# A change to a kernel

A Trainium2 kernel in Tile. Each change is traced through the code before it is run; then its result is given, and at the end why.

## The inputs

From the reference program:

~~~python
D_MODEL = 1024
BATCH = 1
SEQ = 1024
DEPTH = 1
MLA_HEADS = 8
MLA_Q_RANK = 384
MLA_KV_RANK = 256
MLA_NOPE = 64
MLA_ROPE = 32
MLA_V = 64
MLA_WIDTH = MLA_HEADS * MLA_V
ROPE_THETA = 10000.0
Q_BLOCK = 128
GLA_HEADS = 4
GLA_HEAD_K = 64
GLA_HEAD_V = 128
GLA_DK = GLA_HEADS * GLA_HEAD_K
GLA_DV = GLA_HEADS * GLA_HEAD_V
GLA_GATE_RANK = 16
GLA_GATE_NORMALIZER = 16.0
GLA_CHUNK = 64
PLE_DIM = 256
EPS = 1e-6
IN_SPLITS = (
    MLA_Q_RANK,
    MLA_KV_RANK,
    MLA_ROPE,
    MLA_WIDTH,
    GLA_DK,
    GLA_DK,
    GLA_DV,
    GLA_GATE_RANK,
    GLA_DV,
    D_MODEL,
    D_MODEL,
)
IN_WIDTH = sum(IN_SPLITS)
kernel_name = 'hybrid_mla_gla_gated_merge_ple'
_drawn_inputs = setup_inputs
def setup_inputs(seed: int = 0) -> dict:
    key = jax.random.key(seed)
    ks = jax.random.split(key, 24)
    f32 = jnp.float32
    def w(k, shape, fan_in):
        return jax.random.normal(k, shape, f32) * (fan_in ** -0.5)
    def gain(k, shape):
        return 1.0 + 0.02 * jax.random.normal(k, shape, f32)
    x = jax.random.normal(ks[0], (BATCH, SEQ, D_MODEL), f32)
    p = jax.random.normal(ks[1], (DEPTH, BATCH, SEQ, PLE_DIM), f32)
    offs = jax.random.randint(ks[2], (BATCH, 1), 0, 4096, dtype=jnp.int32)
    positions = offs + jnp.arange(SEQ, dtype=jnp.int32)[None, :]
    return {
        'x': x,
        'p': p,
        'positions': positions,
        'norm_in_g': gain(ks[3], (DEPTH, D_MODEL)),
        'w_in': w(ks[4], (DEPTH, D_MODEL, IN_WIDTH), D_MODEL),
        'q_norm_g': gain(ks[5], (DEPTH, MLA_Q_RANK)),
        'w_uq': w(ks[6], (DEPTH, MLA_Q_RANK, MLA_HEADS * (MLA_NOPE + MLA_ROPE)), MLA_Q_RANK),
        'kv_norm_g': gain(ks[7], (DEPTH, MLA_KV_RANK)),
        'w_ukv': w(ks[8], (DEPTH, MLA_KV_RANK, MLA_HEADS * (MLA_NOPE + MLA_V)), MLA_KV_RANK),
        'w_gk_up': w(ks[9], (DEPTH, GLA_GATE_RANK, GLA_DK), GLA_GATE_RANK),
        'b_gk': 0.1 * jax.random.normal(ks[10], (DEPTH, GLA_DK), f32),
        'gla_norm_g': gain(ks[11], (DEPTH, GLA_HEAD_V)),
        'w_mla_br': w(ks[12], (DEPTH, MLA_WIDTH, D_MODEL), MLA_WIDTH),
        'w_gla_br': w(ks[13], (DEPTH, GLA_DV, D_MODEL), GLA_DV),
        'w_out': w(ks[14], (DEPTH, D_MODEL, D_MODEL), D_MODEL),
        'w_ple': w(ks[15], (DEPTH, PLE_DIM, D_MODEL), PLE_DIM),
        'ple_norm_g': gain(ks[16], (DEPTH, D_MODEL)),
        'ple_gate_norm_g': gain(ks[17], (DEPTH, D_MODEL)),
        'w_ple_gate': w(ks[18], (DEPTH, D_MODEL, D_MODEL), D_MODEL),
        'final_norm_g': gain(ks[19], (D_MODEL,)),
    }
def setup_inputs(seed=0):
    import zlib
    import numpy as np
    out = dict(_drawn_inputs(seed))
    spreads = {}
    factors = {'norm_in_g': 4.885,
     'q_norm_g': 8.0,
     'kv_norm_g': 8.0,
     'b_gk': 4.464,
     'gla_norm_g': 29.001,
     'ple_norm_g': 50.168,
     'ple_gate_norm_g': 64.0,
     'final_norm_g': 8.024}
    for name, (base, spread) in spreads.items():
        noise = np.random.default_rng([zlib.crc32(name.encode()), seed]).standard_normal(out[name].shape)
        drawn = base * np.exp(spread * noise) if base else spread * noise
        out[name] = __import__('jax').numpy.asarray(drawn.astype(out[name].dtype))
    for name, factor in factors.items():
        out[name] = (out[name] * factor).astype(out[name].dtype)
    return out
~~~

## The kernel

This version passes the check below. Parts that the changes do not touch are left out, as marked.

~~~python
import math
import numpy as np
import concourse.bass as bass
import concourse.tile as tile
from concourse import mybir
F32 = mybir.dt.float32
F32R = mybir.dt.float32r
I32 = mybir.dt.int32
AF = mybir.ActivationFunctionType
ALU = mybir.AluOpType
PSUM = bass.MemoryType.PSUM
DRAM = bass.MemoryType.DRAM
P = 128
S = 1024
D = 1024
HALF = 512
EPS = 1e-6
HEADS = 8
SCALE = (64 + 32) ** -0.5
NSLOT = 35
NMORE = 4
NTMP = 6
NG = 6
V_IN, V_Q, V_KV, V_BGK, V_GLA, V_PLE, V_PG, V_FIN = 0, 8, 11, 13, 15, 16, 24, 32
NVEC = 40
C_ID, C_GM, C_CM, C_RST, C_FREQ, C_SGN = 0, 128, 256, 1280, 1792, 1793
NCST = 1795
MAGIC = 12582912.0
TWO_PI = 2.0 * math.pi
def _pieces(v):
    a = np.float64(v)
    out = []
    for _ in range(2):
        m, e = math.frexp(a)
        p = math.ldexp(round(math.ldexp(m, 12)), e - 12)
        out.append(p)
        a = a - p
    out.append(float(np.float32(a)))
    return out
def hybrid_kernel(tc, a, out):
    nc = tc.nc
    from contextlib import ExitStack
    with ExitStack() as ctx:
        sp = ctx.enter_context(tc.tile_pool(name="slots", bufs=1))
        cp = ctx.enter_context(tc.tile_pool(name="cst", bufs=1))
        tp = ctx.enter_context(tc.tile_pool(name="tmp", bufs=NTMP))
        sm = ctx.enter_context(tc.tile_pool(name="small", bufs=4))
        dr = ctx.enter_context(tc.tile_pool(name="scratch", bufs=1, space=DRAM))
# ... lines 49 to 52 left out
        def uid(name):
            count[0] += 1
            return f"{name}_{count[0]}"
        def alloc(dt=F32, name="t"):
            i = free.pop(0)
            t = pools[i >= NSLOT].tile([P, S], dt, tag=f"s{i}", name=uid(name))
            held[id(t)] = (i, t)
            return t
        def drop(*ts):
            for t in ts:
                if id(t) in held:
                    i, _ = held.pop(id(t))
                    free.append(i)
        def big(dt, name):
            return sp.tile([P, 8 * S], dt, tag="big", name=name)
        def t2(name, dt=F32):
            return tp.tile([P, HALF], dt, tag="t2", name=uid(name))
        def small(name, w, dt=F32, bufs=4):
            return sm.tile([P, w], dt, tag=f"{name}{w}", name=uid(name), bufs=bufs)
        def f(t):
            return t.bitcast(F32)
        def hs(h):
            return slice(h * HALF, (h + 1) * HALF)
        ident = cp.tile([P, P], F32, name="ident")
        ones = cp.tile([P, P], F32, name="ones")
        wm0 = cp.tile([P, NVEC + 128], F32, name="wm0")
        vec = wm0[:, 0:NVEC]
        fs = cp.tile([P, 3], F32, name="fs")
        rx = cp.tile([P, 8], F32, name="rx")
        nc.gpsimd.memset(ones, 1.0)
        ones_r = cp.tile([P, P], F32R, name="ones_r")
        nc.scalar.activation(ones_r, ones, AF.Copy)
        warm = cp.tile([P, 1], F32, name="warm")
        nc.scalar.activation(warm, ones[:, 0:1], AF.Exp)
        def col(c):
            return vec[:, c : c + 1]
        def psum_pool(tags, ps):
            def get(tag, name="ps"):
                w, bufs = tags[tag]
                return ps.tile([P, w], F32, tag=tag, name=uid(name), bufs=bufs)
            return get
        def split(dst_hi, dst_lo, src, eng=None):
            nc.scalar.activation(dst_hi, src, AF.Copy)
            (eng or nc.vector).tensor_tensor(dst_lo, src, f(dst_hi), op=ALU.subtract)
        def split_gain(dst_hi, dst_lo, src, g):
            nc.scalar.activation(dst_hi, src, AF.Copy, scale=g)
            nc.vector.scalar_tensor_tensor(dst_lo, src, g, f(dst_hi), op0=ALU.mult, op1=ALU.subtract)
        def load_w(src, w, eng=None):
            raw = alloc(F32, "wr")
            nc.sync.dma_start(raw[:, :w], src)
            hi = alloc(F32R, "wh")
            lo = hi[:, HALF:S] if w <= HALF else alloc(F32R, "wl")
            split(hi[:, :w], lo[:, :w], raw[:, :w], eng)
            drop(raw)
            return hi, lo
        def mm3(ps, lh, ll, rh, rl, first, last):
            nc.tensor.matmul(ps, lh, rh, start=first, stop=False)
            nc.tensor.matmul(ps, lh, rl, start=False, stop=False)
            nc.tensor.matmul(ps, ll, rh, start=False, stop=last)
        def bank(get, hi, lo, w, c0, kts, xh, xl, h, evict, tag="d"):
            ps = get(tag, "d")
            n = len(kts)
            for i, kt in enumerate(kts):
                c = slice(c0 + kt * w, c0 + kt * w + w)
                mm3(ps[:w], hi[:, c], lo[:, c], xh[kt][:, hs(h)], xl[kt][:, hs(h)], i == 0, i == n - 1)
            evict(h, ps)
        def stream(get, jobs, xh, xl, primed=None, ahead=1, order=None):
            order = order or [(n, h) for n in range(len(jobs)) for h in range(2)]
            ws, todo = {}, list(dict.fromkeys(n for n, _ in order))
            if primed:
                ws[todo.pop(0)] = primed
            def fetch():
                if todo:
                    n = todo.pop(0)
                    ws[n] = load_w(jobs[n][0], jobs[n][1] * jobs[n][2])
            while len(ws) < ahead:
                fetch()
            yield
            left = dict.fromkeys(range(len(jobs)), 2)
            for n, h in order:
                src, w, nk, evict = jobs[n]
                if left[n] == 2:
                    fetch()
                bank(get, *ws[n], w, 0, range(nk), xh, xl, h, evict)
                left[n] -= 1
                if not left[n]:
                    drop(*ws.pop(n))
                yield
        def newton(dst, ss, n, w):
            v = small("nv", w)
            nc.vector.tensor_scalar(v, ss, 1.0 / n, EPS, op0=ALU.mult, op1=ALU.add)
            yi = small("ny", w, I32)
            nc.vector.tensor_scalar(yi, v.bitcast(I32), 1, None, op0=ALU.logical_shift_right)
            nc.vector.tensor_scalar(yi, yi, -1, 1597463007, op0=ALU.mult, op1=ALU.add)
            y = yi.bitcast(F32)
            for it in range(3):
                t = small("nt", w)
                nc.vector.tensor_tensor(t, y, y, op=ALU.mult)
                nc.vector.scalar_tensor_tensor(t, t, -0.5, v, op0=ALU.mult, op1=ALU.mult)
                o = dst if it == 2 else small("nz", w)
                nc.vector.scalar_tensor_tensor(o, t, 1.5, y, op0=ALU.add, op1=ALU.mult)
                y = o
        def newton1(dst, s1, s2, n):
            v = small("mv", 1)
            nc.vector.tensor_scalar(v, s1, s2, 0.5 / n, op0=ALU.add, op1=ALU.mult)
            yi = small("my", 1, I32)
            nc.vector.tensor_scalar(yi, v.bitcast(I32), 1, None, op0=ALU.logical_shift_right)
            nc.vector.tensor_scalar(yi, yi, -1, 1593268703 - 2**31, op0=ALU.mult, op1=ALU.add)
            y = yi.bitcast(F32)
            for it in range(3):
                t = small("mt", 1)
                nc.vector.tensor_scalar(t, y, y, v, op0=ALU.mult, op1=ALU.mult)
                o = dst if it == 2 else small("mz", 1)
                nc.vector.tensor_scalar(o, t, 1.5, y, op0=ALU.subtract, op1=ALU.mult)
                y = o
        def rstd_rows(get, tag, acc, n, r):
            pr = get(tag, "ss")
            for tb in range(8):
                nc.tensor.matmul(pr[:, tb : tb + 1], acc[:, tb * P : (tb + 1) * P], ones[:, 0:1], start=True, stop=True)
            newton(r, pr[:, :8], n, 8)
        def rstd_parts(r):
            rh, rl = small("rh", 8, F32R, bufs=2), small("rl", 8, bufs=2)
            nc.scalar.activation(rh, r, AF.Copy)
            nc.vector.tensor_tensor(rl, r, f(rh), op=ALU.subtract)
            return f(rh), rl
        def rstd_bcast(get, tag, parts, h):
            pb = get(tag, "rb")[:, :HALF]
            for i, r in enumerate(parts):
                dg = t2("dg", F32R)
                nc.vector.tensor_tensor(
                    dg.rearrange("p (t c) -> p t c", c=P),
                    ident.unsqueeze(1).to_broadcast([P, 4, P]),
                    r[:, 4 * h : 4 * h + 4].unsqueeze(2).to_broadcast([P, 4, P]),
                    op=ALU.mult,
                )
                nc.tensor.matmul(pb, ones_r, dg, start=i == 0, stop=i == 1)
            return pb
        d_e = [dr.tile([P, S], F32, name=f"d_e{m}") for m in range(8)]
        d_gm = [dr.tile([P, S], F32, name=f"d_gm{m}") for m in range(4)]
        d_ta = [dr.tile([P, S], F32, name=f"d_ta{m}") for m in range(8)]
        d_tb = [dr.tile([P, S], F32, name=f"d_tb{m}") for m in range(8)]
        d_rc = [dr.tile([1, HALF], F32, name=f"d_rc{n}") for n in range(16)]
        d_rq = [[dr.tile([P, S], F32, name=f"d_rq{g}{y}") for y in range(2)] for g in range(2)]
        d_zb = [dr.tile([P, S], F32, name=f"d_zb{m}") for m in range(8)]
        W_GQ, W_GK, W_GG, W_GM, W_MA, W_CQ, W_CKV, W_MB = 0, 2, 4, 8, 12, 20, 23, 25
        def job(i, evict):
            return (a["w_in"][i * P : (i + 1) * P, :], P, 8, evict)
# ... lines 200 to 203 left out
        gk = [gqkv[:, (2 + t) * S : (3 + t) * S] for t in range(2)]
        def vtok(tb):
            return gqkv[:, 4 * S + tb * HALF : 4 * S + (tb + 1) * HALF]
        with tc.tile_pool(name="ps0", bufs=1, space=PSUM) as ps0:
            get = psum_pool({"d": (HALF, 6), "u": (HALF, 2)}, ps0)
            def ev_misc(h, ps):
                nc.vector.tensor_tensor(kr[:, hs(h)], ps, rb[:, hs(h)], op=ALU.mult)
            def ev_q(t):
                def ev(h, ps):
                    nc.vector.scalar_tensor_tensor(gq[t][:, hs(h)], ps, 0.125, rb[:, hs(h)], op0=ALU.mult, op1=ALU.mult)
                return ev
            def ev_k(t):
                def ev(h, ps):
                    nc.vector.tensor_tensor(gk[t][:, hs(h)], ps, rb[:, hs(h)], op=ALU.mult)
                return ev
# ... lines 219 to 221 left out
            for _ in range(4):
                nc.tensor.matmul(pw.rearrange("p (t c) -> p t c", c=P), ones_r, ones_r.unsqueeze(1).to_broadcast([P, 4, P]), start=True, stop=True)
            nc.sync.dma_start(wm0, a["w_misc"][:, 0 : NVEC + 128])
            xh, xl, xT = [], [], []
            acc = [alloc(F32, "xacc"), alloc(F32, "xacc")]
            first = stream(get, jobs, xh, xl)
            for k in range(8):
                t = alloc(F32, "xT")
                if k == 0:
# ... lines 231 to 235 left out
                    split(w0[0][:, 0:128], w0[1][:, 0:128], wm0[:, NVEC : NVEC + 128])
                else:
                    nc.sync.dma_start(t, a["xT"][k * P : (k + 1) * P, :])
                xh.append(alloc(F32R, f"xh{k}"))
                xl.append(alloc(F32R, f"xl{k}"))
                if k == 0:
# ... lines 242 to 244 left out
                    drop(wr)
                else:
                    split_gain(xh[k], xl[k], t, col(V_IN + k))
                xT.append(t)
# ... lines 249 to 252 left out
            for k in range(8):
                if k < 2:
                    nc.scalar.activation(acc[k], xT[k], AF.Square)
                else:
                    nc.scalar.activation(xT[k], xT[k], AF.Square)
                    eng = nc.gpsimd if k % 2 == 0 else nc.vector
                    eng.tensor_tensor(acc[k % 2], acc[k % 2], xT[k], op=ALU.add)
            nc.vector.tensor_tensor(acc[0], acc[0], acc[1], op=ALU.add)
            drop(*xT)
            rstd_rows(get, "u", acc[0], D, rx)
            drop(*acc)
            parts = rstd_parts(rx)
            for h in range(2):
                pb = rstd_bcast(get, "u", parts, h)
                nc.scalar.activation(rb[:, hs(h)], pb, AF.Copy)
            for h in range(2):
                bank(get, *w0, P, 0, range(8), xh, xl, h, ev_misc)
            drop(*w0)
            for _ in first:
# ... lines 272 to 279 left out
            split(up_h, up_l, up)
            for r, part in enumerate((up_h, up_l, up_h, up_l)):
                nc.sync.dma_start(f(wgk[16 * r : 16 * r + 16]), f(part[16 * r : 16 * r + 16]))
            gci = alloc(I32, "gci")
            nc.sync.dma_start(gci[:, :HALF], a["cmask"])
            gm16 = f(gci[:, HALF : HALF + P])
            nc.sync.dma_start(gm16, a["cst"][:, C_GM : C_GM + P])
            glow = alloc(F32R, "glow")
            nc.scalar.activation(glow[64:128], kr[64:128], AF.Copy)
            nc.vector.tensor_tensor(glow[96:128], kr[96:128], f(glow[96:128]), op=ALU.subtract)
            bt = [alloc(F32, f"b{t}") for t in range(2)]
            order = [(h, t) for h in range(2) for t in range(2)]
            ms = {}
            for h, t in order:
                pz = get("u", "z")
                e_, ms[h, t] = bt[t][:, hs(h)], t2("zm")
                nc.tensor.matmul(pz, wgk[:, t * P : (t + 1) * P], glow[64:128, hs(h)], start=True, stop=True)
                nc.scalar.activation(e_, pz, AF.Abs, bias=col(V_BGK + t))
                nc.vector.tensor_scalar(ms[h, t], pz, col(V_BGK + t), 0.0, op0=ALU.add, op1=ALU.min)
            for t in range(2):
                nc.scalar.activation(bt[t], bt[t], AF.Exp, scale=-1.0)
            for t in range(2):
                nc.scalar.activation(bt[t], bt[t], AF.Ln, bias=1.0)
            for h, t in order:
                m_ = ms[h, t]
                nc.vector.tensor_tensor(m_, m_, bt[t][:, hs(h)], op=ALU.subtract)
                nc.vector.tensor_tensor_scan(bt[t][:, hs(h)], rst, m_, 0.0, op0=ALU.mult, op1=ALU.add)
            drop(glow, gcst, wg)
            cs = [alloc(F32, "cs") for _ in range(2)]
            def rope_tables():
                nc.sync.dma_start(fs, a["cst"][:, C_FREQ : C_FREQ + 3])
# ... lines 311 to 314 left out
                drop(posi)
                nc.vector.tensor_scalar(ang, ang, fs[:, 0:1], None, op0=ALU.mult)
                kk = alloc(F32, "kk")
                for step in (2048.0, 1.0):
                    yield
                    nc.vector.tensor_scalar(kk, ang, 1.0 / (TWO_PI * step), MAGIC, op0=ALU.mult, op1=ALU.add)
                    nc.vector.tensor_scalar(kk, kk, MAGIC, None, op0=ALU.subtract)
                    for c in _pieces(TWO_PI * step):
                        yield
                        nc.vector.scalar_tensor_tensor(ang, kk, -c, ang, op0=ALU.mult, op1=ALU.add)
                pi_f = 3.1415925
                nc.vector.tensor_scalar(ang, ang, pi_f, -pi_f, op0=ALU.min, op1=ALU.max)
                nc.scalar.activation(cs[0], ang, AF.Sin, scale=0.5)
                nc.scalar.activation(cs[1], ang, AF.Sin, scale=fs[:, 1:2])
                nc.scalar.activation(kk[32:64], ang[32:64], AF.Sin, scale=fs[32:64, 2:3])
                nc.vector.tensor_tensor(cs[0], cs[0], cs[0], op=ALU.mult)
                yield
                nc.vector.tensor_scalar(cs[0], cs[0], -2.0, 1.0, op0=ALU.mult, op1=ALU.add)
                nc.vector.tensor_tensor(kr[0:32], kr[0:32], cs[0][0:32], op=ALU.mult)
                nc.vector.tensor_tensor(kk[0:32], kr[32:64], kk[32:64], op=ALU.mult)
                yield
                nc.vector.tensor_tensor(kr[0:32], kr[0:32], kk[0:32], op=ALU.add)
                split(krt[0:32], krt[32:64], kr[0:32])
                nc.scalar.activation(krt[64:96], f(krt[0:32]), AF.Copy, scale=0.5)
                nc.scalar.activation(krt[96:128], f(krt[32:64]), AF.Copy, scale=0.5)
                drop(ang, kk, kr)
                yield
            krt = alloc(F32R, "krt")
            rope = rope_tables()
            wv += [load_w(a["w_gv"][:, j * S : (j + 1) * S], S) for j in range(2, 4)]
            for tb in range(8):
                ps = get("d", "gv")
                for kt in range(8):
                    hi, lo = wv[kt // 2]
                    c = slice((kt % 2) * HALF, (kt % 2 + 1) * HALF)
                    xs = slice(tb * P, (tb + 1) * P)
                    mm3(ps, xh[kt][:, xs], xl[kt][:, xs], hi[:, c], lo[:, c], kt == 0, kt == 7)
                nc.scalar.activation(vtok(tb), ps, AF.Copy, scale=rx[:, tb : tb + 1])
                for _ in range(2):
                    next(rope, None)
            for hi, lo in wv:
                drop(hi, lo)
        with tc.tile_pool(name="psG", bufs=1, space=PSUM) as psG:
            gctx = ExitStack()
            gp = gctx.enter_context(tc.tile_pool(name="gtmp", bufs=NG))
            get = psum_pool({"d": (HALF, 2), "L": (S, 2), "o": (HALF, 1), "u": (HALF, 1)}, psG)
            def g2(name, dt=F32):
                return gp.tile([P, HALF], dt, tag="g2", name=uid(name))
            def state_tile(t):
                return gp.tile([P, P], F32, tag=f"st{t}", name=uid("st"), bufs=6)
            sg = [alloc(F32, f"sg{m}") for m in range(4)]
            def scaled(h, ps):
                z = t2("z")
                nc.vector.tensor_tensor(z, ps, rb[:, hs(h)], op=ALU.mult)
                return z
            def halved(h, ps):
                z = t2("z")
                nc.vector.scalar_tensor_tensor(z, ps, 0.5, rb[:, hs(h)], op0=ALU.mult, op1=ALU.mult)
                return z
            def ev_gg(m):
                def ev(h, ps):
                    z, th = halved(h, ps), t2("th")
                    nc.scalar.activation(th, z, AF.Tanh)
                    nc.vector.scalar_tensor_tensor(sg[m][:, hs(h)], th, 1.0, z, op0=ALU.add, op1=ALU.mult)
                return ev
            def ev_gm(m):
                def ev(h, ps):
                    z, th = halved(h, ps), t2("th")
                    nc.scalar.activation(th, z, AF.Tanh)
                    nc.vector.scalar_tensor_tensor(z, th, 1.0, z, op0=ALU.add, op1=ALU.mult)
                    nc.sync.dma_start(d_gm[m][:, hs(h)], z)
                return ev
            def ev_t(dst):
                def ev(h, ps):
                    z = scaled(h, ps)
                    nc.scalar.activation(z, z, AF.Tanh, scale=0.5)
                    nc.sync.dma_start(dst[:, hs(h)], z)
                return ev
            lat, lat_big = {}, []
            def ev_c(nm, n):
                lat[nm] = ([None] * n, [None])
                def of(j):
                    def ev(h, ps):
                        raw, acc_ = lat[nm]
                        if not lat_big:
                            lat_big.append(big(F32, "latents"))
                        if h == 0:
                            o0 = 0 if nm == "ckv" else 3
                            acc_[0] = lat_big[0][:, o0 * S : (o0 + 1) * S]
                            raw[j] = lat_big[0][:, (o0 + 1 + j) * S : (o0 + 2 + j) * S]
                        x = raw[j][:, hs(h)]
                        nc.vector.tensor_tensor(x, ps, rb[:, hs(h)], op=ALU.mult)
                        if j == 0:
                            nc.scalar.activation(acc_[0][:, hs(h)], x, AF.Square)
                        else:
                            sq = t2("csq")
                            nc.scalar.activation(sq, x, AF.Square)
                            nc.gpsimd.tensor_tensor(acc_[0][:, hs(h)], acc_[0][:, hs(h)], sq, op=ALU.add)
                    return ev
                return of
            ev_ckv, ev_cq = ev_c("ckv", 2), ev_c("cq", 3)
            state = [None, None]
            def gla(t, h):
                q, k, b = gq[t][:, hs(h)], gk[t][:, hs(h)], bt[t][:, hs(h)]
                def level(B):
                    n = HALF // (2 * B)
                    def v(x):
                        return x.rearrange("p (n two b) -> p n two b", two=2, b=B)
# ... lines 423 to 431 left out
                    return r_
                def rows(hd):
                    return slice(64 * hd, 64 * hd + 64)
                def cross(L, lt, rt):
                    for c in range(4):
                        for hd in range(2):
                            cs = slice(c * P, (c + 1) * P)
                            nc.tensor.matmul(
                                L[:, hd * HALF + c * P : hd * HALF + (c + 1) * P],
                                lt[rows(hd), cs],
                                rt[rows(hd), cs],
                                start=True,
                                stop=True,
                            )
                kd = g2("kd")
# ... lines 447 to 454 left out
                for c in range(4):
                    nc.tensor.transpose(pk[:, c * P : (c + 1) * P], kd[:, c * P : (c + 1) * P], ident)
                kdT = g2("kdT")
                nc.scalar.activation(kdT, pk, AF.Copy)
                pu = get("u", "U")
                for c in range(4):
                    tb = 4 * h + c
                    for hd in range(2):
                        e0 = (2 * t + hd) * P
                        nc.tensor.matmul(
                            pu[rows(hd), c * P : (c + 1) * P],
                            kdT[:, c * P + 64 * hd : c * P + 64 * hd + 64],
                            vtok(tb)[:, e0 : e0 + P],
                            start=True,
                            stop=True,
                        )
                states = []
                for c in range(4):
                    states.append(state[t])
                    s_ = state_tile(t)
                    if state[t] is None:
                        nc.vector.tensor_copy(s_, pu[:, c * P : (c + 1) * P])
                    else:
                        nc.vector.scalar_tensor_tensor(
                            s_, state[t], dec[:, c : c + 1], pu[:, c * P : (c + 1) * P], op0=ALU.mult, op1=ALU.add
                        )
                    state[t] = s_
                qe = g2("qe")
                nc.scalar.activation(qe, b, AF.Exp, scale=1.0 / 16.0)
                nc.vector.tensor_tensor(qe, qe, q, op=ALU.mult)
                yield
                at = alloc(F32, "at")
                L = get("L", "L16")
                r16 = level(16)
# ... lines 489 to 491 left out
                for c in range(4):
                    for hd in range(2):
                        o0, i0 = hd * HALF + c * P, c * P
                        nc.tensor.matmul(
                            L[0:64, o0 + 64 : o0 + 128], r64[rows(hd), i0 : i0 + 64], r64[rows(hd), i0 + 64 : i0 + 128], start=True, stop=True
                        )
                yield
                r32 = level(32)
                for hd in range(2):
                    for c in range(4):
                        for j in (0, 64):
                            o0, i0 = hd * HALF + c * P + j, c * P + j
                            nc.tensor.matmul(
                                L[j : j + 32, o0 + 32 : o0 + 64],
                                r32[rows(hd), i0 : i0 + 32],
                                r32[rows(hd), i0 + 32 : i0 + 64],
                                start=True,
                                stop=True,
                                tile_position=(64 * hd, j),
                            )
                at8 = at.rearrange("p (c n) -> p c n", c=8)
                nc.vector.tensor_tensor(at8, L.rearrange("p (c n) -> p c n", c=8), gm16.unsqueeze(1).to_broadcast([P, 8, P]), op=ALU.mult)
                yield
                def put(L, i):
                    nc.vector.copy_predicated(
                        at8,
                        gci[:, i * P : (i + 1) * P].unsqueeze(1).to_broadcast([P, 8, P]),
                        L.rearrange("p (c n) -> p c n", c=8),
                    )
                for i, B in enumerate((8, 4, 2)):
                    r_ = level(B)
                    L = get("L", f"L{B}")
                    cross(L, r_, r_)
                    put(L, i)
                    yield
                dd, rq, rk = g2("dd"), g2("rq"), g2("rk")
                def v2(x):
                    return x.rearrange("p (n two) -> p n two", two=2)
                d0 = dd[:, 0:256]
                nc.vector.tensor_tensor(d0, v2(b)[:, :, 1], v2(b)[:, :, 0], op=ALU.subtract)
                nc.vector.tensor_scalar(d0, d0, -1280.0, None, op0=ALU.max)
                nc.scalar.activation(dd[:, 256:512], d0, AF.Exp, scale=-1.0 / 16.0)
                nc.scalar.activation(d0, d0, AF.Exp, scale=1.0 / 16.0)
                nc.gpsimd.tensor_copy(v2(rq)[:, :, 0], v2(q)[:, :, 0])
                nc.gpsimd.tensor_copy(v2(rk)[:, :, 0], v2(k)[:, :, 0])
                nc.vector.tensor_tensor(v2(rq)[:, :, 1], v2(q)[:, :, 1], d0, op=ALU.mult)
                nc.vector.tensor_tensor(v2(rk)[:, :, 1], v2(k)[:, :, 1], dd[:, 256:512], op=ALU.mult)
                L = get("L", "L1")
                cross(L, rk, rq)
                put(L, 3)
                yield
                ss = small("gss", 8)
                oss = []
                prev = None
                for hd in range(2):
                    po = get("o", "o")
                    e0 = (2 * t + hd) * P
                    for c in range(4):
                        tb = 4 * h + c
                        cs = slice(c * P, (c + 1) * P)
                        st = states[c]
                        i1 = nc.tensor.matmul(
                            po[:, cs],
                            at[:, hd * HALF + c * P : hd * HALF + (c + 1) * P],
                            vtok(tb)[:, e0 : e0 + P],
                            start=True,
                            stop=st is None,
                        )
                        if c:
                            tc.add_manual_dep(
                                i1.ins,
                                prev.ins.name,
                                mybir.DependencyInfo(mybir.DependencyClass.NoSync, mybir.DependencyReason.DATA),
                                reason="one group at a time in a bank",
                            )
                        prev = i1
                        if st is not None:
                            prev = nc.tensor.matmul(po[:, cs], qe[rows(hd), cs], st[rows(hd), :], start=False, stop=True)
                    os_ = g2("os")
                    nc.scalar.activation(os_, po, AF.Copy)
                    junk = t2("junk")
                    for c in range(4):
                        cs = slice(c * P, (c + 1) * P)
                        nc.scalar.activation(junk[:, cs], os_[:, cs], AF.Square, accum_out=ss[:, hd * 4 + c : hd * 4 + c + 1])
                    oss.append(os_)
                drop(at)
                yield
                rs = small("grs", 8)
                newton(rs, ss, 128, 8)
                yield
                for hd in range(2):
                    m = 2 * t + hd
                    os_ = oss[hd]
                    o4 = os_.rearrange("p (c n) -> p c n", c=4)
                    nc.gpsimd.tensor_tensor(o4, o4, rs[:, hd * 4 : hd * 4 + 4].unsqueeze(2).to_broadcast([P, 4, P]), op=ALU.mult)
                    pt = get("u", "oT")
                    for c in range(4):
                        nc.tensor.transpose(pt[:, c * P : (c + 1) * P], os_[:, c * P : (c + 1) * P], ident)
                    nc.vector.scalar_tensor_tensor(sg[m][:, hs(h)], pt, col(V_GLA), sg[m][:, hs(h)], op0=ALU.mult, op1=ALU.mult)
                yield
            jobs = [job(W_GG + m, ev_gg(m)) for m in range(4)]
            jobs += [job(W_GM + m, ev_gm(m)) for m in range(4)]
            jobs += [job(W_MA + m, ev_t(d_ta[m])) for m in range(8)]
            jobs += [job(W_MB + m, ev_t(d_tb[m])) for m in range(8)]
            jobs += [job(W_CKV + j, ev_ckv(j)) for j in range(2)]
            jobs += [job(W_CQ + j, ev_cq(j)) for j in range(3)]
            fill = stream(get, jobs, xh, xl)
            next(fill)
            def steps():
                for h in range(2):
                    for t in range(2):
                        yield from gla(t, h)
            next(fill)
            n_left = 2 * len(jobs) - 5
            for _ in steps():
                next(fill)
                n_left -= 1
            drop(*bt, gci)
            gctx.close()
            pools[1] = ctx.enter_context(tc.tile_pool(name="slots2", bufs=1))
            free.extend(range(NSLOT, NSLOT + NMORE))
            oh, ol = [], []
            for m in range(4):
                oh.append(alloc(F32R, "oh"))
                ol.append(alloc(F32R, "ol"))
                split(oh[m], ol[m], sg[m])
                drop(sg[m])
                next(fill)
            def finish_latent(get, t1_, t2_, nm, nfeat, gcol):
                raw, (acc_,) = lat[nm]
                n = len(raw)
                ch = [alloc(F32R, "ch") for _ in range(n)]
                cl = [alloc(F32R, "cl") for _ in range(n)]
                r = small("rstd", 8)
                rstd_rows(get, t1_, acc_, nfeat, r)
                parts = rstd_parts(r)
                for h in range(2):
                    pb = rstd_bcast(get, t2_, parts, h)
                    for j in range(n):
                        xs = raw[j][:, hs(h)]
                        nc.vector.scalar_tensor_tensor(xs, xs, col(gcol + j), pb, op0=ALU.mult, op1=ALU.mult)
                        split(ch[j][:, hs(h)], cl[j][:, hs(h)], xs)
                return ch, cl
            getB = []
            def ev_yb(m):
                def ev(h, ps):
                    tb_ = t2("tb")
                    nc.sync.dma_start(tb_, d_tb[m][:, hs(h)])
                    nc.vector.scalar_tensor_tensor(tb_, tb_, 1.0, ps, op0=ALU.add, op1=ALU.mult)
                    nc.sync.dma_start(d_zb[m][:, hs(h)], tb_)
                return ev
            yb = stream(lambda *x: getB[0](*x), [(a["w_gla_br"][m * P : (m + 1) * P, :], P, 4, ev_yb(m)) for m in range(8)], oh, ol)
            for n in range(n_left - 5):
                next(fill)
            kvh, kvl = finish_latent(get, "o", "L", "ckv", 256, V_KV)
            next(fill)
            next(fill)
            next(fill)
            next(yb)
            for _ in fill:
                pass
            drop(*xh, *xl, rb)
        with tc.tile_pool(name="psB", bufs=1, space=PSUM) as psB:
            get = psum_pool({"d": (HALF, 4), "S": (HALF, 3), "o": (HALF, 1)}, psB)
            getB.append(get)
            cmask = alloc(F32, "cm")
            nc.sync.dma_start(cmask, a["cst"][:, C_CM : C_CM + S])
            wv_ = load_w(a["w_v"], S)
            for _ in range(2):
                next(yb)
            qh, ql = finish_latent(get, "o", "S", "cq", 384, V_Q)
            for _ in range(4):
                next(yb)
            qk = {}
            def rope_queries(g):
                hi, lo = load_w(a["w_qr"][g * P : (g + 1) * P, :], 384)
                def ev(h, ps):
                    t1, t_ = t2("rt"), t2("rt")
                    nc.vector.tensor_tensor(t1, ps, cs[0][:, hs(h)], op=ALU.mult)
                    nc.vector.tensor_tensor(t_[0:64], ps[64:128], cs[1][64:128, hs(h)], op=ALU.mult)
                    nc.vector.tensor_tensor(t_[64:128], ps[0:64], cs[1][0:64, hs(h)], op=ALU.mult)
                    nc.gpsimd.tensor_tensor(t1, t1, t_, op=ALU.add)
                    rh, rl = t2("rh", F32R), t2("rl", F32R)
                    split(rh, rl, t1)
                    for y, r_ in enumerate((rh, rl)):
                        nc.sync.dma_start(d_rq[g][y][:, hs(h)], f(r_))
                for h in range(2):
                    bank(get, hi, lo, P, 0, range(3), qh, ql, h, ev)
                    yield
                drop(hi, lo)
            def make_pair(pr):
                hi, lo = load_w(a["w_qk"][pr * P : (pr + 1) * P, :], 640)
                yield
                for nm in ("qh", "ql", "kh", "kl"):
                    for hn in (2 * pr, 2 * pr + 1):
                        qk[nm, hn] = alloc(F32R, nm)
                for y, nm in enumerate(("kh", "kl")):
                    nc.sync.dma_start(f(qk[nm, 2 * pr][64:96]), f(krt[32 * y : 32 * y + 32]))
                for y, nm in enumerate(("qh", "ql")):
                    d_ = d_rq[pr // 2][y].rearrange("(s h r) c -> h s r c", s=2, h=4)[2 * pr % 4]
                    for s_ in range(2):
                        nc.sync.dma_start(f(qk[nm, 2 * pr][64 + 16 * s_ : 80 + 16 * s_]), d_[s_])
                def ev(x):
                    def ev_(h, ps):
                        split(qk[x + "h", 2 * pr + 1][:, hs(h)], qk[x + "l", 2 * pr + 1][:, hs(h)], ps)
                    return ev_
                for x, c0, n, xh_, xl_ in (("q", 0, 3, qh, ql), ("k", 384, 2, kvh, kvl)):
                    for h in range(2):
                        bank(get, hi, lo, P, c0, range(n), xh_, xl_, h, ev(x))
                        yield
                    for y in range(2):
# ... lines 703 to 705 left out
                        for r in (0, 32):
                            if x == "k":
                                nc.sync.dma_start(t1[r : r + 32], f(krt[64 + 32 * y : 96 + 32 * y]))
                            else:
                                d_ = d_rq[pr // 2][y].rearrange("(s h r) c -> h s r c", s=2, h=4)[2 * pr % 4 + 1]
                                for s_ in range(2):
# ... lines 712 to 714 left out
            for tb in range(8):
                ps = get("d", "v")
                hi, lo = wv_
                for kt in range(2):
                    c = slice(kt * HALF, (kt + 1) * HALF)
                    xs = slice(tb * P, (tb + 1) * P)
                    mm3(ps, kvh[kt][:, xs], kvl[kt][:, xs], hi[:, c], lo[:, c], kt == 0, kt == 1)
                v4 = vp[:, tb * S : (tb + 1) * S].rearrange("p (n two e) -> p n two e", two=2, e=64)
                split(v4[:, :, 0, :], v4[:, :, 1, :], ps.rearrange("p (n e) -> p n e", e=64))
# ... lines 724 to 729 left out
            def scores(hn, hf, res):
                if hf:
                    sl = [alloc(F32, "p") for _ in range(4)]
                    views = sl
                else:
                    sl = [alloc(F32, "p") for _ in range(2)]
                    views = [sl[0][:, 896:1024], sl[1][:, 0:256], sl[0][:, 512:896], sl[0][:, 0:512]]
                den4 = small("den", 4)
                qh_, ql_, kh_, kl_ = (qk[n, hn][0 : 128 if hn % 2 else 96] for n in ("qh", "ql", "kh", "kl"))
                for qb in range(4 * hf, 4 * hf + 4):
                    w = (qb + 1) * P
                    qs = slice(qb * P, (qb + 1) * P)
                    den = den4[:, qb - 4 * hf : qb - 4 * hf + 1]
                    pt = views[qb - 4 * hf]
                    nm = 3.0e38
                    for c0 in range(0, w, HALF):
                        c = slice(c0, min(w, c0 + HALF))
                        cw = c.stop - c0
                        st = get("S", "s")[:, :cw]
                        mm3(st, qh_[:, qs], ql_[:, qs], kh_[:, c], kl_[:, c], True, True)
                        low, nm = nm, small("nm", 1)
                        nc.vector.tensor_tensor_reduce(
                            out=pt[:, c],
                            in0=st,
                            in1=cmask[:, S - cw : S] if c.stop == w else cmask[:, 0:cw],
                            scale=-SCALE,
                            scalar=low,
                            op0=ALU.add,
                            op1=ALU.min,
                            accum_out=nm,
# ... lines 760 to 767 left out
            def weighted(hn, hf, pq, sl, rc4):
                pr, odd = divmod(hn, 2)
                r = slice(64 * odd, 64 * odd + 64)
                ro = slice(64 - 64 * odd, 128 - 64 * odd)
                prc = get("d", "rcT")
                nc.tensor.transpose(prc[0:4, 0:P], rc4, ident)
                rr = small("rr", P, bufs=2)
                nc.vector.tensor_copy(rr[0:4], prc[0:4, 0:P])
# ... lines 776 to 780 left out
                nc.gpsimd.tensor_tensor(gt[r], gt[r], rB[r], op=ALU.mult)
                po = get("o", "o")
                nk = 4 * hf + 4
                late_ = []
                def product(kb, n0, ts_):
                    vv = vp[:, kb * S + hn * P : kb * S + (hn + 1) * P]
                    nc.tensor.matmul(po[:, n0:], vv, ts_[:, n0:HALF], start=kb == 0, stop=False)
                    nc.tensor.matmul(po[:, n0:], vv, ts_[:, HALF + n0 : S], start=False, stop=kb == nk - 1)
                    drop(ts_)
                for kb in range(nk):
# ... lines 791 to 793 left out
                    for j in range(j0, 4):
                        nc.tensor.transpose(pt[:, j * P : (j + 1) * P], pq[j][:, kb * P : (kb + 1) * P], ident)
                    ts_ = alloc(F32R, "pt")
                    th, tl = ts_[:, 0:HALF], ts_[:, HALF:S]
# ... lines 798 to 803 left out
                drop(*sl)
                if og[pr] is None:
                    og[pr] = alloc(F32, "og")
                oo = og[pr][r, hs(hf)]
                nc.scalar.activation(oo, po[ro], AF.Copy)
                nc.vector.tensor_tensor(oo, po[r], oo, op=ALU.add)
                nc.gpsimd.tensor_tensor(oo, oo, gt[r], op=ALU.mult)
                yield
            mh, ml = [], []
            getC, ooh, ool = [], [], []
            def ev_ya(m):
                def ev(h, ps):
                    if h == 0:
                        mh.append(alloc(F32R, "mh"))
                        ml.append(alloc(F32R, "ml"))
                    ta, zb = t2("ta"), t2("zb")
                    nc.sync.dma_start(ta, d_ta[m][:, hs(h)])
                    nc.sync.dma_start(zb, d_zb[m][:, hs(h)])
                    nc.vector.scalar_tensor_tensor(ta, ta, 1.0, ps, op0=ALU.add, op1=ALU.mult)
                    nc.vector.tensor_tensor(ta, ta, zb, op=ALU.add)
                    split(mh[m][:, hs(h)], ml[m][:, hs(h)], ta)
                return ev
# ... lines 826 to 829 left out
            def parts(pr, h):
                if len(ooh) == pr:
                    ooh.append(alloc(F32R, "oh"))
                    ool.append(alloc(F32R, "ol"))
                split(ooh[pr][:, hs(h)], ool[pr][:, hs(h)], og[pr][:, hs(h)])
                if h:
                    drop(og[pr])
            re_ = cp.tile([P, 8], F32, name="re")
            def embed():
# ... lines 839 to 847 left out
                for tb in range(8):
                    xs = slice(tb * P, (tb + 1) * P)
                    for c in range(2):
                        ps = get("d", "e")
                        for kt in range(2):
                            mm3(ps, pe[kt][0][:, xs], pe[kt][1][:, xs], we[kt][0][:, hs(c)], we[kt][1][:, hs(c)], kt == 0, kt == 1)
                        er, junk = t2("er"), t2("junk")
                        nc.scalar.activation(er, ps, AF.Copy)
                        nc.scalar.activation(junk, er, AF.Square, accum_out=s2[:, 2 * tb + c : 2 * tb + c + 1])
                        nc.gpsimd.tensor_tensor(er, er, gb[:, hs(c)], op=ALU.mult)
                        nc.sync.dma_start(d_e[tb][:, hs(c)], er)
                        yield
                s1 = small("es", 8)
                nc.vector.tensor_reduce(s1, s2.rearrange("p (t c) -> p t c", c=2), axis=mybir.AxisListType.X, op=ALU.add)
                newton(re_, s1, D, 8)
                nc.vector.tensor_scalar(re_, re_, 0.5, None, op0=ALU.mult)
# ... lines 864 to 866 left out
            def pump():
                if side and next(side[0], 0) == 0:
                    if side.pop(0) is yb:
                        drop(*oh, *ol)
# ... lines 871 to 922 left out
        with tc.tile_pool(name="psC", bufs=1, space=PSUM) as psC:
# ... lines 924 to 932 left out
            def ev_x2(m):
                def ev(h, ps):
                    if h == 0:
                        gh.append(alloc(F32R, "gh"))
                        gl.append(alloc(F32R, "gl"))
                    xs = t2("xr")
                    nc.sync.dma_start(xs, a["xT"][m * P : (m + 1) * P, hs(h)])
                    nc.vector.scalar_tensor_tensor(xs, ps, 0.5, xs, op0=ALU.mult, op1=ALU.add)
                    split_gain(gh[m][:, hs(h)], gl[m][:, hs(h)], xs, col(V_PG + m))
                    late.append((m, h, xs))
                return ev
            def turn():
                m, h, xs = late.pop(0)
                pt = get("t", "xt")
                for j in range(4):
                    nc.tensor.transpose(pt[:, j * P : (j + 1) * P], xs[:, j * P : (j + 1) * P], ident)
                nc.scalar.activation(x2m[:, 4 * h : 4 * h + 4, m * P : (m + 1) * P], pt.rearrange("p (t c) -> p t c", t=4), AF.Copy)
            late = []
            def load_pg(b):
                src, n = (a["w_pgA"][b * P : (b + 1) * P], 2) if b < 2 else (a["w_pgB"], 4)
                return [load_w(src[:, j * S : (j + 1) * S], S) for j in range(n)]
# ... lines 954 to 965 left out
            dn = cp.tile([P, 1], F32, name="dn")
# ... lines 967 to 975 left out
            s3 = cp.tile([P, 32], F32, name="s3")
            QW = 256
# ... lines 978 to 1024 left out
def _tiles(w, cols, width=P):
    K = w.shape[0]
    n = len(cols) // width
    w = w[:, np.asarray(cols)].reshape(K // P, P, n, width)
    return np.ascontiguousarray(w.transpose(2, 1, 0, 3).reshape(n * P, K // P * width))
# ... lines 1030 to 1033 left out
    def lvl(B):
        return (j // (2 * B) == i // (2 * B)) & (j % (2 * B) < B) & (i % (2 * B) >= B)
# ... lines 1036 to 1040 left out
    rows = np.arange(P)
# ... lines 1042 to 1049 left out
def _layout(inputs):
# ... lines 1051 to 1058 left out
    cq, ckv, kr, gm, gq, gk, gv, gl, gg, ma, mb = seg
# ... lines 1060 to 1065 left out
    for pr in range(4):
        A, B = 2 * pr, 2 * pr + 1
# ... lines 1068 to 1071 left out
    rows = [np.arange(h * 96 + 64 + s, h * 96 + 80 + s) for g4 in (0, 4) for s in (0, 16) for h in range(g4, g4 + 4)]
# ... lines 1073 to 1083 left out
    o["w_gk_up"] = np.ascontiguousarray(np.tile(g["w_gk_up"][0], (4, 1)))
# ... lines 1085 to 1089 left out
def kernel(**inputs):
# ... lines 1091 to 1094 left out
    aps = {
        n: nc.dram_tensor(f"in_{n}", v.shape, mybir.dt.from_np(v.dtype), kind="ExternalInput").ap() for n, v in arrays.items()
    }
    out = nc.dram_tensor("out_0", (S, D), F32, kind="ExternalOutput").ap()
# ... lines 1099 to 1104 left out
~~~

## The check

Each version is built for the chip and then run in the instruction-level simulator with its race detector on. The run must end, and the outputs must be finite and agree with the reference within bounds. A version can fail by a data race, a semaphore race, a deadlock, NaN or inf, wrong values, a read of memory that it has not written, or a refusal by the build. The simulator fills memory that was never written with NaN and refuses most reads of bytes that still belong to an earlier tile. Tile gives a tile its slot at its first write; tiles of one tag take their slots in the order in which the code first writes them, while other ready work may be reordered; a deadlock over slots is found when the kernel is built.

## Change 1, to the kernel above

~~~diff
--- before.py
+++ after.py
@@ -357,7 +357,7 @@
         with tc.tile_pool(name="psG", bufs=1, space=PSUM) as psG:
             gctx = ExitStack()
             gp = gctx.enter_context(tc.tile_pool(name="gtmp", bufs=NG))
-            get = psum_pool({"d": (HALF, 2), "L": (S, 2), "o": (HALF, 1), "u": (HALF, 1)}, psG)
+            get = psum_pool({"d": (HALF, 3), "L": (S, 2), "u": (HALF, 1)}, psG)
             def g2(name, dt=F32):
                 return gp.tile([P, HALF], dt, tag="g2", name=uid(name))
             def state_tile(t):
@@ -542,33 +542,33 @@
                 yield
                 ss = small("gss", 8)
                 oss = []
-                prev = None
+                po = get("L", "o")
+                prev = [None, None]
+                for c in range(4):
+                    tb = 4 * h + c
+                    cs = slice(c * P, (c + 1) * P)
+                    st = states[c]
+                    for part in range(2 if st is None else 3):
+                        for hd in range(2):
+                            o = po[:, hd * HALF + c * P : hd * HALF + (c + 1) * P]
+                            e0 = (2 * t + hd) * P
+                            r = rows(hd ^ (part == 1))
+                            if part < 2:
+                                lt, rt = at[r, hd * HALF + c * P : hd * HALF + (c + 1) * P], vtok(tb)[r, e0 : e0 + P]
+                            else:
+                                lt, rt = qe[r, cs], st[r, :]
+                            i1 = nc.tensor.matmul(o, lt, rt, start=part == 0, stop=part == (1 if st is None else 2))
+                            if prev[hd]:
+                                tc.add_manual_dep(
+                                    i1.ins,
+                                    prev[hd].ins.name,
+                                    mybir.DependencyInfo(mybir.DependencyClass.NoSync, mybir.DependencyReason.DATA),
+                                    reason="one group at a time in a bank",
+                                )
+                            prev[hd] = i1
                 for hd in range(2):
-                    po = get("o", "o")
-                    e0 = (2 * t + hd) * P
-                    for c in range(4):
-                        tb = 4 * h + c
-                        cs = slice(c * P, (c + 1) * P)
-                        st = states[c]
-                        i1 = nc.tensor.matmul(
-                            po[:, cs],
-                            at[:, hd * HALF + c * P : hd * HALF + (c + 1) * P],
-                            vtok(tb)[:, e0 : e0 + P],
-                            start=True,
-                            stop=st is None,
-                        )
-                        if c:
-                            tc.add_manual_dep(
-                                i1.ins,
-                                prev.ins.name,
-                                mybir.DependencyInfo(mybir.DependencyClass.NoSync, mybir.DependencyReason.DATA),
-                                reason="one group at a time in a bank",
-                            )
-                        prev = i1
-                        if st is not None:
-                            prev = nc.tensor.matmul(po[:, cs], qe[rows(hd), cs], st[rows(hd), :], start=False, stop=True)
                     os_ = g2("os")
-                    nc.scalar.activation(os_, po, AF.Copy)
+                    nc.scalar.activation(os_, po[:, hs(hd)], AF.Copy)
                     junk = t2("junk")
                     for c in range(4):
                         cs = slice(c * P, (c + 1) * P)
@@ -643,7 +643,7 @@
             yb = stream(lambda *x: getB[0](*x), [(a["w_gla_br"][m * P : (m + 1) * P, :], P, 4, ev_yb(m)) for m in range(8)], oh, ol)
             for n in range(n_left - 5):
                 next(fill)
-            kvh, kvl = finish_latent(get, "o", "L", "ckv", 256, V_KV)
+            kvh, kvl = finish_latent(get, "u", "L", "ckv", 256, V_KV)
             next(fill)
             next(fill)
             next(fill)
~~~

### Trace

1. The diff, hunk by hunk.
- Hunk 1: pool `psG` drops tag `"o"` (HALF, 1) and raises `"d"` from 2 to 3 bufs; `"L"` (S, 2) and `"u"` (HALF, 1) stay.
- Hunk 2: the GLA output product goes into one `po = get("L", "o")` tile of [128, 1024] fp32, head `hd` in columns `hd*512` onward. Each 128-row contraction of `at` with `vtok` is cut into two 64-row parts, the state matmul becomes part 2, the heads alternate, and a NoSync chain `prev[hd]` runs per head. The eviction reads `po[:, hs(hd)]`.
- Hunk 3: `finish_latent` for `ckv` takes tag `"u"` in place of `"o"` for its `rstd_rows` tile.

2. Does PSUM still fit? A bank is 2 KiB, 512 fp32 per partition. Before: d 2 + L 2×2 + o 1 + u 1 = 8 banks. After: d 3 + L 4 + u 1 = 8 banks, 16384 bytes of 16384. It fits exactly.

3. Is tag `"o"` still asked of this `get`? In the printed `psG` block the two users were `get("o", "o")` and the `ckv` call, both changed. `weighted` and the `cq` call use the `psB` getter, which keeps `"o"`. Lines 423 to 431, 447 to 454 and 489 to 491 are left out. `rstd_rows` writes `pr[:, tb : tb + 1]` for tb 0 to 7 and `newton` reads `pr[:, :8]`; the `"u"` tile has the same width, and its earlier holder, `pt = get("u", "oT")` of the last `gla`, is released by the `scalar_tensor_tensor` into `sg[m]`. No cycle arises there.

4. Can `po` get an `"L"` slot? Per `gla` call the tag now serves L16, L8, L4, L2, L1 and `po`, with two slots. L2 is released by `put(L, 2)`, L1 by `put(L, 3)`. The matmuls into `po` read `at`, which needs `put(L, 3)` anyway, so a slot is free by then. `po` is released by the two copies into `os_`, which need `g2` slots in the same order as before. The next call's L16 waits at most on these releases, none of which depends on it.

5. Is the arithmetic unchanged? With `r = rows(hd ^ (part == 1))`:
- hd 0: part 0 rows 0:64, part 1 rows 64:128, part 2 `rows(0)` = 0:64.
- hd 1: part 0 rows 64:128, part 1 rows 0:64, part 2 `rows(1)` = 64:128.

Parts 0 and 1 together cover all 128 key rows of `at[:, hd*HALF + c*P : ...]` against the same rows of `vtok(tb)[:, e0 : e0 + P]`, so their sum is the old product. Part 2 is the old `qe[rows(hd), cs]` by `st[rows(hd), :]`. In each matmul both operands start on the same partition, 0 or 64, both are fp32 in SBUF as before, and the output is [128, 128] in PSUM. `at` is fully written by the `at8` multiply before the `put` calls.

6. Do the flags hold? For h 0, c 0, `states[0]` is None: `range(2)`, start on part 0, stop on part 1. For c 1 to 3 and for all of h 1: start on part 0, stop on part 2. Columns 0:512 of `po` (hd 0) fill one bank, A; columns 512:1024 (hd 1) fill the other, B. A start clears the written-bits of its own bank only, and the `prev[hd]` chain keeps chunk c's group finished before chunk c+1 starts in that bank. A start in B leaves A's open group alone. Columns 0 to 1023 are all written before the copies of `po[:, hs(hd)]`. Values agree provided the writes do not collide.

7. Which row tile writes which bank? The Trainium skill, TensorE: Matmul & The Clock Gate, says the tile row follows the start partition of the operands and that matmuls in distinct row groups run concurrently, starting a few nanoseconds apart; matmuls start and finish in program order but overlap. Program order for h 0, t 0:
- c 0: (1) A cols 0:128, rows 0:64, start; (2) B cols 512:640, rows 64:128, start; (3) A 0:128, rows 64:128; (4) B 512:640, rows 0:64.
- c 1: (5) A 128:256, rows 0:64, start; (6) B, rows 64:128, start; (7) A, rows 64:128; (8) B, rows 0:64; (9) A, rows 0:64; (10) B, rows 64:128.
- last trip, h 1, c 3: A 384:512 by rows 0:64, 64:128, 0:64; B 896:1024 by rows 64:128, 0:64, 64:128.

So each bank is written from both row tiles, on all four quadrants (128 output partitions). In the old code bank `"o"` saw a full 128-row matmul and then one 64-row matmul of a single row tile; two different 64-row tiles never shared it. `cross` likewise keeps row tile `hd` in bank `hd`.

8. Does anything separate (1) from (3)? The Trainium skill, PSUM — Partial Sum Buffer, states that different row tiles cannot access one bank at the same time, that software has to synchronise them, and that two such writes of one tiling mode into one bank × quadrant raise the collision error. The only edge added is `DependencyClass.NoSync`, which fixes order and carries no semaphore. Tile gives two TensorE instructions queue order only, and the remedy for row tiles is a PSUM tile of their own; here both share `po`. No wait on the completion of (1) stands before (3).

9. Does the interleave close it? The XOR is built for that: (3) follows (2) in rows 64:128, and (2) starts after (1). If same-row-tile matmuls stream one after another, (1) would be nearly over when (3) begins, and in program order the chip could survive it. That is a timing argument: the Trainium skill has the drain of one matmul overlapping the fill of the next, and gives no rule that an intervening matmul counts as synchronisation. Further, nothing pins (2) between (1) and (3): the chains are per head, `prev[0]` and `prev[1]`, and the two heads write different banks. Matmuls of `fill` may also be slotted in by the scheduler, without any guarantee. Both (3) after (1) and (4) after (2) remain writes to the same bytes from different row tiles with queue order alone.

10. Removed waits. The single `"o"` slot made head 1 wait for head 0's copy. Now the copy of `po[:, hs(0)]` reads bank A while TensorE may still write bank B: different banks, and Tile orders each copy after the matmuls of its columns. The third `"d"` buffer only adds overlap for `bank`.

11. Weighing. Space, slots, shapes, flags and sums all close in steps 2 to 6 and 10. The open fault is steps 7 to 9: matmul (3), rows 64:128, accumulating onto bank A columns 0:128 right behind matmul (1), rows 0:64, with only a NoSync edge, first met in `gla(0, 0)` and repeated in every chunk. A pass needs the interleave to be accepted as separation; a refusal at build is a smaller possibility. The forecast is a PSUM bank conflict reported as a data race.

Verdict before the run: it fails with a data race (chance of passing: 33 in 100).

### Result

The version failed with a data race.

~~~text
PsumBankConflict: PSUM bank conflict (core 0): PE WRITE(o_186_1345) and the earlier PE WRITE(o_186_1345) both use PSUM bank 0, partitions 0-31, and nothing orders them: the earlier instruction is PE instruction #745 and engine PE is only synchronized with PE instructions through #720. PSUM collision: two Tensor Engine matmuls from different row tiles (stationary operands at SBUF partitions 0 and 64, tiling mode 64x128) write the same PSUM bank quadrant (partitions 0-127 and 0-127) without ordering. The PE array runs different row tiles of one tiling mode concurrently; on trn2 this is NRT error 1004 (PSUM_COLLISION) at 4 or more fp32 columns per matmul and silently wrong sums at 1-2 columns.
Prior Instruction I-1346 :  PE Matmult wait:S[DVE_49]>=144 out=[dt.float32@o_186_1345_set:[[1024, 128], [1, 128]]] in=[dt.float32@gqkv_137_set+4096:[[8192, 64], [1, 128]], dt.float32@at_137_987_set:[[1024, 64], [1, 128]]] start_tensor_calc=True stop_tensor_calc=False tile_size=(64, 128) tile_position=(0, 0) 
Current Instruction I-1348 :  PE Matmult out=[dt.float32@o_186_1345_set:[[1024, 128], [1, 128]]] in=[dt.float32@gqkv_137_set+528384:[[8192, 64], [1, 128]], dt.float32@at_137_987_set+65536:[[1024, 64], [1, 128]]] start_tensor_calc=False stop_tensor_calc=True tile_size=(64, 128) tile_position=(64, 0) 
~~~

## Trying a fix

Steps 7 and 8 found it: I-1346, PE #745 at position (0, 0), and I-1348 at (64, 0) write bank 0 with PE synchronised only through #720. The product needs one 128-row matmul; split halves would need 2048 fp32 columns to have separate banks, and `po` has 1024.

~~~diff
--- before.py
+++ after.py
@@ -549,14 +549,13 @@
                     cs = slice(c * P, (c + 1) * P)
                     st = states[c]
-                    for part in range(2 if st is None else 3):
+                    for part in range(1 if st is None else 2):
                         for hd in range(2):
                             o = po[:, hd * HALF + c * P : hd * HALF + (c + 1) * P]
                             e0 = (2 * t + hd) * P
-                            r = rows(hd ^ (part == 1))
-                            if part < 2:
-                                lt, rt = at[r, hd * HALF + c * P : hd * HALF + (c + 1) * P], vtok(tb)[r, e0 : e0 + P]
+                            if part == 0:
+                                lt, rt = at[:, hd * HALF + c * P : hd * HALF + (c + 1) * P], vtok(tb)[:, e0 : e0 + P]
                             else:
-                                lt, rt = qe[r, cs], st[r, :]
-                            i1 = nc.tensor.matmul(o, lt, rt, start=part == 0, stop=part == (1 if st is None else 2))
+                                lt, rt = qe[rows(hd), cs], st[rows(hd), :]
+                            i1 = nc.tensor.matmul(o, lt, rt, start=part == 0, stop=part == (0 if st is None else 1))
                             if prev[hd]:
                                 tc.add_manual_dep(
~~~

Each bank of `po` now sees the full-height product and the state matmul of one row tile, `rows(hd)`, as the passing kernel's `"o"` bank did. The shared `"L"` tile, alternating heads and third `"d"` buffer stay, at 8 banks. The remaining risk is a fault hidden behind the first, in the `"L"` reuse or the `"u"` tile of `finish_latent`; both have releases that close, so a pass is likely. Chance of passing: 89 in 100.

The patched version passed the check.

The passing run confirms the forecast and the patch cures the fault, though it was not run on a chip. "The product needs one 128-row matmul" is too strong: `"L": (S, 2)` has two slots, 2048 columns in all, room for split halves in separate banks, with an add after them to join the sums. "As the passing kernel's `"o"` bank did" holds per tile only: that one bank served both heads in turn, so it saw both row tiles, with head 0's copy between them. The patch gives up the 64-row split of the `at` product. The shared tile, alternating heads and third `"d"` buffer stay.

## Why change 1 failed

The rule comes from the message and from the Trainium skill, PSUM — Partial Sum Buffer, which agree: different row tiles of one tiling mode may not write one bank × quadrant unsynchronised. With 128 columns per matmul a chip would raise error 1004 where the two overlap (not run). Before the change each `"o"` tile had 128-row matmuls and matmuls of one 64-row tile only, never two row tiles of one mode.

The trace in hindsight. The forecast was right. Steps 7 to 9 decided it: step 7 listed the writes of both row tiles into one bank, and step 8 found only the `NoSync` edge between them. One remark in step 7 is too strong: that two different 64-row tiles never shared the old `"o"` bank holds per tile only, since with one buffer head 0 (rows 0:64) and head 1 (rows 64:128) used that bank in turn, separated by the wait for head 0's copy that step 10 names. The result settles the doubt of step 9 for the check: only I-1347, in the code the other head's matmul, stands between I-1346 and I-1348, and the checker finds nothing that orders the two. The message does not print where I-1347 ran. As for the rest, the build refusal left open in step 11 did not occur. Steps 3 and 4 rested on left-out lines for other users of tags `"o"` and `"L"`; the build went through. The patched version passed, so no second fault was hidden behind the first.

To carry over. When a change cuts a contraction into parts of 64 or 32 rows, list for each PSUM bank and quadrant the start partitions of the operands whose matmuls write it. Two row tiles of one tiling mode that write one bank × quadrant need separate banks or quadrants, a completion wait, an explicit drain or, as in the patch, a full-height matmul in place of the parts; for the check, a `NoSync` edge or an interleaved matmul does not separate them.
